# A change to a kernel

A Trainium2 kernel in raw Bass. Each change is traced through the code before it is run; then its result is given, and at the end why.

## The inputs

From the reference program:

~~~python
D_MODEL = 2048
BATCH = 1
SEQ = 256
DEPTH = 1
GLA_W = 3 * D_MODEL // 8
MLSTM_W = 3 * D_MODEL // 8
SGU_W = D_MODEL - GLA_W - MLSTM_W
GLA_HEADS = 4
GLA_DV = GLA_W // GLA_HEADS
GLA_DK = GLA_DV // 2
GLA_GATE_RANK = 16
GLA_GATE_TAU = 16.0
MLSTM_HEADS = 4
MLSTM_DV = MLSTM_W // MLSTM_HEADS
MLSTM_DK = MLSTM_DV // 2
CONV_WIDTH = 4
SGU_GROUPS = 4
SGU_CH = SGU_W // SGU_GROUPS
SGU_BLOCK = 128
REC_CHUNK = 64
D_FF = -(-8 * D_MODEL // 768) * 256
EPS = 1e-6
kernel_name = "hymba_style_gla_mlstm_gmlp_hybrid"
_drawn_inputs = setup_inputs
def setup_inputs(seed: int = 0) -> dict:
    key = jax.random.key(seed)
    ks = jax.random.split(key, 20)
    L, D = DEPTH, D_MODEL
    nrm = lambda k, shape, scale: jax.random.normal(k, shape, jnp.float32) * scale
    p = sum(_proj_sizes())
    gk = GLA_HEADS * GLA_DK
    mk = MLSTM_HEADS * MLSTM_DK
    return {
        "x": nrm(ks[0], (BATCH, SEQ, D), 1.0),
        "norm_mix": 1.0 + nrm(ks[1], (L, D), 0.1),
        "w_in": nrm(ks[2], (L, D, p), D ** -0.5),
        "gla_a2": nrm(ks[3], (L, GLA_GATE_RANK, gk), GLA_GATE_RANK ** -0.5),
        "gla_ab": nrm(ks[4], (L, gk), 0.1),
        "gla_norm": 1.0 + nrm(ks[5], (L, GLA_W), 0.1),
        "ml_conv": nrm(ks[6], (L, CONV_WIDTH, 2 * mk), CONV_WIDTH ** -0.5),
        "ml_ib": nrm(ks[7], (L, MLSTM_HEADS), 0.1),
        "ml_fb": 3.0 + 3.0 * jax.random.uniform(ks[8], (L, MLSTM_HEADS), jnp.float32),
        "ml_norm": 1.0 + nrm(ks[9], (L, MLSTM_W), 0.1),
        "sgu_ln_g": 1.0 + nrm(ks[10], (L, SGU_W), 0.1),
        "sgu_ln_b": nrm(ks[11], (L, SGU_W), 0.1),
        "sgu_w": nrm(ks[12], (L, SGU_GROUPS, SGU_BLOCK, SGU_BLOCK), SGU_BLOCK ** -0.5),
        "sgu_b": 1.0 + nrm(ks[13], (L, SGU_GROUPS, SGU_BLOCK), 0.1),
        "w_out": nrm(ks[14], (L, D, D), D ** -0.5),
        "norm_ffn": 1.0 + nrm(ks[15], (L, D), 0.1),
        "w_gu": nrm(ks[16], (L, D, 2 * D_FF), D ** -0.5),
        "w_down": nrm(ks[17], (L, D_FF, D), D_FF ** -0.5),
        "norm_final": 1.0 + nrm(ks[18], (D,), 0.1),
    }
def setup_inputs(seed=0):
    import zlib
    import numpy as np
    out = dict(_drawn_inputs(seed))
    spreads = {}
    factors = {'gla_ab': 3.929, 'ml_ib': 64.0, 'sgu_ln_b': 2.737}
    for name, (base, spread) in spreads.items():
        noise = np.random.default_rng([zlib.crc32(name.encode()), seed]).standard_normal(out[name].shape)
        drawn = base * np.exp(spread * noise) if base else spread * noise
        out[name] = __import__('jax').numpy.asarray(drawn.astype(out[name].dtype))
    for name, factor in factors.items():
        out[name] = (out[name] * factor).astype(out[name].dtype)
    return out
~~~

## The kernel

This version passes the check below. Parts that the changes do not touch are left out, as marked.

~~~python
from contextlib import ExitStack
import concourse.bass as bass
from concourse import mybir
F32 = mybir.dt.float32
F32R = mybir.dt.float32r
I8 = mybir.dt.int8
ALU = mybir.AluOpType
ACT = mybir.ActivationFunctionType
AX_X = mybir.AxisListType.X
P = 128
D = 2048
T = 256
NB = T // P
H = 4
DV = 192
DK = 96
AW = H * DV
CW = D - 2 * AW
RANK = 16
TAU = 16.0
FF = 5632
EPS = 1e-6
KC = D // P
FC = FF // P
GW = 512
UC = 2
R = 4
# ... lines 28 to 30 left out
MQ, MK, MV, MO, MI, MF = 2320, 2704, 3088, 3856, 4624, 4628
SU, SV = 4632, 5144
IN_GROUPS = [(GQ, GW, 0), (GW, GW, GW), (2048, 272, 2048), (1024, GW, 1024), (1536, GW, 1536),
             (MQ, GW, MQ), (MQ + GW, GW, MQ + GW), (MO + GW, 264, MO + GW),
             (SV, GW, 0), (SU, GW, MQ), (MQ + 1024, GW, MQ + 1024), (MO, GW, MO)]
TOKW = 4632
UPG = KC // UC
UPD = FC // UC
NG_IN, NG_OUT, NG_FF, NG_DN = len(IN_GROUPS), D // GW, FF // GW, D // GW
U_OUT = NG_IN * UPG
U_FF = U_OUT + NG_OUT * UPG
U_DN = U_FF + NG_FF * 2 * UPG
MIX_A, MIX_C, MIX_B = [0, 1, 2], [6, 7], [3, 4, 5]
LEVEL_AT, AT_O_A, AT_OT_A = 38, 70, 82
AT_IF, AT_RAW, AT_MB = 66, 74, 78
CONV_AT = [79, 84, 88, 93]
AT_V, AT_U, AT_LN, AT_MIXED, AT_OT_C = 76, 87, (83, 85), 88, 93
AT_TANH, AT_SC, AT_O_B, AT_OT_B, AT_MO = 95, 96, 99, 103, 100
MIXED_A, MIXED_C, MIXED_B = 6, 10, 16
WARM = 8
LAST = R
START_UNITS = [0, 2, 4, 5]
OUT_ORDER = [(n, k) for n in (0, 1) for k in MIX_A + MIX_C] + [(n, k) for n in (0, 1) for k in MIX_B] \
    + [(n, k) for n in (2, 3) for k in range(UPG)]
OUT_DONE = [U_OUT + max(i for i, (m, _k) in enumerate(OUT_ORDER) if m == n) + 1 for n in range(NG_OUT)]
OUT_AT = [112, 116, 123]
OUT_T_AT = [111, 115, 122]
def hybrid_layer(nc, x, norm_mix, w_in, gla_a2, gla_ab, gla_norm, ml_conv, ml_ib, ml_fb, ml_norm,
                 sgu_ln_g, sgu_ln_b, sgu_w, sgu_b, w_out, norm_ffn, w_gu, w_down, norm_final, out):
    ctx = ExitStack()
    with ctx:
        def sb(name, shape, dt=F32, where=None):
            return (where or ctx).enter_context(nc.sbuf_tensor(name, shape, dt))
        sems = {}
        def sem(name):
            if name not in sems:
                sems[name] = ctx.enter_context(nc.semaphore(name))
            return sems[name]
        raw = sb("raw", [P, R, UC * GW])
        w_hi = sb("w_hi", [P, R, UC * GW], F32R)
        w_lo = sb("w_lo", [P, R, UC * GW], F32R)
        hT_hi = sb("hT_hi", [P, KC, T], F32R)
        hT_lo = sb("hT_lo", [P, KC, T], F32R)
# ... lines 74 to 77 left out
        ss_x, ms_x, rs_x = stat[:, 0:2], stat[:, 2:4], stat[:, 4:6]
# ... lines 79 to 84 left out
        mv_c = stat[:, 78:82]
        rs_c = stat[:, 82:84]
        tot_h, tot_f = stat[:, 84:86], stat[:, 86:88]
        stat_b = sb("stat_b", [P, 72])
        aT = stat_b[:, 0:8]
        mT = stat_b[:, 8:16]
        em = stat_b[:, 16:24]
        den = stat_b[:, 24:32]
        rden = stat_b[:, 32:40]
        ss_b, ms_b, rs_b, fac_b = stat_b[:, 40:48], stat_b[:, 48:56], stat_b[:, 56:64], stat_b[:, 64:72]
        early = ExitStack()
        tok = sb("tok", [P, NB, TOKW], where=early)
        mixT_hi = sb("mixT_hi", [P, KC, T], F32R, early)
# ... lines 98 to 105 left out
        gates = sb("gates", [H, 6, T], where=early)
# ... lines 107 to 125 left out
        x1f = x1[:, :, :].rearrange("p b n -> p (b n)")
        gn_row, mn_row = x1f[:, 0:AW], x1f[:, AW:2 * AW]
        lng_row, lnb_row = x1f[:, 1536:2048], x1f[:, 2048:2560]
        sguw = x1f[:, 2560:3072].rearrange("p (g s) -> p g s", g=H)
        sguT = x1f[:, 3072:3584].rearrange("p (g s) -> p g s", g=H)
        sel = x1f[0:H, 3584:4096].rearrange("p (h n) -> p h n", h=H)
        g_dif = gwork[:, 0:H * T]
        g_q = gwork[:, H * T:H * T + H * T // 2]
        g_tmp = gwork[:, H * T:2 * H * T]
        g_k = gwork[:, 2080:2080 + H * T]
        PAD = T + 4
        def gl_u(b):
            return tok[:, b, GG:GG + GW]
        def gl_v(b):
            return tok[:, b, GV:GV + GW]
# ... lines 141 to 144 left out
        acc = ctx.enter_context(nc.psum_tensor("acc", [P, 4, GW], F32))
        mx = ctx.enter_context(nc.psum_tensor("mx", [P, 4, GW], F32))
        loaded = [sem(f"w_loaded{s}") for s in range(R)]
        hi_ready, lo_ready, unit_used = sem("w_hi_ready"), sem("w_lo_ready"), sem("unit_used")
        def weights(w, row0, c0, width):
            return w[row0:row0 + UC * P, bass.ds(c0, width)].rearrange("(k p) n -> p k n", p=P)
        block = ctx.enter_context(nc.Block())
        @block.sync
        def _(sp):
            def load(w, u, slot, row0, c0, width, first=False):
                if not first:
                    sp.wait_ge(lo_ready, u - R + 1)
                sp.dma_start(raw[:, slot, 0:UC * width].rearrange("p (k n) -> p k n", k=UC),
                             weights(w, row0, c0, width)).then_inc(loaded[slot], 16)
# ... lines 159 to 187 left out
        def _(pool):
            chain = [0]
            def link(ins):
                chain[0] += 1
                ins.then_inc(sem("pool_chain"), 1)
                pool.wait_ge(sem("pool_chain"), chain[0])
            def rsqrt_mean(dst, tmp, total, n, eps, done):
                link(pool.tensor_scalar(tmp, total, 1.0 / n, eps, ALU.mult, ALU.add))
                pool.tensor_tensor(dst, tmp, minus_half[:, 0:dst.shape[1]], ALU.pow).then_inc(done, 1)
            link(pool.memset(ident[:, :], 0.0))
            pool.affine_select(out=ident[:, :], in_=ident[:, :], compare_op=ALU.not_equal, fill=1.0, base=0,
                               pattern=[[-1, P]], channel_multiplier=1).then_inc(sem("ident_ready"), 1)
            link(pool.memset(minus_half, -0.5))
            pool.wait_ge(sem("x_loaded13"), 16)
# ... lines 202 to 208 left out
                             (gn_row, gla_norm.partition_broadcast(P)), (mn_row, ml_norm.partition_broadcast(P)),
                             (lng_row, sgu_ln_g.partition_broadcast(P)), (lnb_row, sgu_ln_b.partition_broadcast(P))):
                pool.dma_start(dst, src).then_inc(sem("small_loaded"), 16)
            link(pool.memset(sel[:, :, :], 0.0))
            pool.affine_select(out=sel[:, :, :], in_=sel[:, :, :], compare_op=ALU.not_equal, fill=1.0, base=0,
                               pattern=[[-1, H], [0, P]], channel_multiplier=1).then_inc(sem("consts"), 1)
            pool.memset(ones[:, :], 1.0).then_inc(sem("consts"), 1)
            link(pool.memset(levels[:, :, :], 1.0))
            for i in range(7):
                half = 64 >> i
                v = levels[:, i, :].rearrange("p (b r) -> p b r", r=2 * half)
# ... lines 220 to 225 left out
                                        pattern=[[2 * half, nb], [0, 2 * half]], channel_multiplier=-1))
            pool.affine_select(out=levels[:, 7, :], in_=levels[:, 7, :], compare_op=ALU.is_equal, fill=0.0, base=0,
                               pattern=[[-1, P]], channel_multiplier=1).then_inc(sem("consts"), 1)
            pool.wait_ge(sem("x_squared"), NB)
            rsqrt_mean(rs_x, ms_x, ss_x, D, EPS, sem("rs_x_ready"))
            pool.wait_ge(sem("rowsT_psum"), 1)
            pool.memset(scA[:, :, :], 0.0).then_inc(sem("consts"), 1)
            pool.memset(scB[:, :, :], 0.0).then_inc(sem("consts"), 1)
            pool.memset(g_k, 0.0).then_inc(sem("consts"), 1)
            pool.wait_ge(sem("sguw_loaded"), 16)
            pool.affine_select(out=sguw, in_=sguw, compare_op=ALU.is_ge, fill=0.0, base=0,
                               pattern=[[0, H], [-1, P]], channel_multiplier=1).then_inc(sem("sguw_tril"), 1)
            pool.wait_ge(sem("gla_squared"), NB * H)
            rsqrt_mean(rs_a, ms_a, ss_a, DV, EPS, sem("rs_a_ready"))
# ... lines 240 to 243 left out
            pool.affine_select(out=scA[:, :, 0:P], in_=scA[:, :, 0:P], compare_op=ALU.is_ge, fill=0.0, base=0,
                               pattern=[[0, H], [1, P]], channel_multiplier=-1).then_inc(sem("ml_causal"), 1)
            pool.affine_select(out=scB[:, :, :], in_=scB[:, :, :], compare_op=ALU.is_ge, fill=0.0, base=0,
                               pattern=[[0, H], [1, P]], channel_multiplier=-1).then_inc(sem("ml_causal"), 1)
            pool.wait_ge(sem("ms_b_ready"), 1)
            rsqrt_mean(rs_b, ms_b, ms_b, 1, EPS, sem("rs_b_ready"))
            pool.wait_ge(sem("mix_lo"), MIXED_B)
            for b in range(NB):
                pool.dma_start(x1[:, b, :], x[b * P:(b + 1) * P, :]).then_inc(sem("x_again"), 16)
            pool.wait_ge(sem("tot_h_ready"), 1)
            rsqrt_mean(rs_h, ms_h, tot_h, D, EPS, sem("rs_h_ready"))
            pool.wait_ge(unit_used, U_FF)
            pool.dma_start(nf_row[:, :], norm_final.partition_broadcast(P)).then_inc(sem("nf_loaded"), 16)
            for b in range(NB):
# ... lines 258 to 260 left out
        def _(act):
            act.wait_ge(sem("ident_ready"), 1)
            act.activation(stat[:, 88:89], ident[:, 0:1], ACT.Copy).then_inc(sem("table_warm"), 1)
            def high(u, slot, width, uses, fresh=False):
                act.wait_ge(loaded[slot], uses)
                if not fresh:
                    act.wait_ge(unit_used, u - R + 1)
                act.activation(w_hi[:, slot, 0:UC * width], raw[:, slot, 0:UC * width], ACT.Copy)\
                   .then_inc(hi_ready, 1)
            def transposed_high(bank, c, dst, scale, done):
                for i in range(2):
                    act.activation(dst[:, c + i, :], mx[:, bank, i * T:(i + 1) * T], ACT.Copy, scale=scale(c + i))\
                       .then_inc(done, 1)
            def mix_high(batch, bank, c):
                act.wait_ge(sem("mixT_psum"), batch + 1)
                transposed_high(bank, c, mixT_hi, lambda _c: 0.5, sem("mix_hi"))
# ... lines 277 to 280 left out
                    act.wait_ge(sem("rs_x_ready"), 1)
# ... lines 282 to 289 left out
            def softplus(buf, done):
                act.activation(buf, buf, ACT.Exp, scale=-1.0).then_inc(done, 1)
                act.wait_ge(done, 1)
                act.activation(buf, buf, ACT.Ln, bias=1.0).then_inc(done, 1)
            def squares(start, v0, ss, done):
                act.wait_ge(start, 1)
                for b in range(NB):
                    for h in range(H):
                        act.activation(tok[:, b, v0 + h * DV:v0 + (h + 1) * DV],
                                       mx[:, 2 * b + h // 2, (h % 2) * DV:(h % 2 + 1) * DV], ACT.Square,
                                       accum_out=ss[:, b * H + h:b * H + h + 1]).then_inc(done, 1)
            def out_squares(n):
                for b in range(NB):
                    act.wait_ge(sem("residual_added"), 2 * n + b + 1)
                    act.activation(scA[:, 0:2, :].rearrange("p h t -> p (h t)"), x1[:, b, n * GW:(n + 1) * GW],
                                   ACT.Square, accum_out=ss_h[:, b * NG_OUT + n:b * NG_OUT + n + 1])\
                       .then_inc(sem("h_squared"), 1)
                    act.wait_ge(sem("h_squared"), 2 * n + b + 1)
            def out_high(n):
                act.wait_ge(sem("x1T_psum"), n + 1)
                for i in range(2):
                    transposed_high((n % 2) * 2 + i, 4 * n + 2 * i, hT_hi, lambda c: cols[:, KC + c:KC + c + 1],
                                    sem("h2T_hi_ready"))
# ... lines 313 to 319 left out
            for u in range(R, U_FF):
# ... lines 321 to 324 left out
                if u in (5, 6):
                    b = u - 5
                    act.activation(junk, xin[:, b, :], ACT.Square, accum_out=ss_x[:, b:b + 1])\
                       .then_inc(sem("x_squared"), 1)
                    act.wait_ge(sem("x_squared"), b + 1)
                if u == 19:
                    act.wait_ge(sem("sguT_psum"), 1)
# ... lines 332 to 358 left out
                if u == AT_RAW + 4:
                    act.wait_ge(sem("ml_raw_psum"), 1)
                    act.wait_ge(sem("ml_pad"), 1)
                    act.activation(mraw[:, 0:H, 3:3 + T], mx[0:DK, 0:2, :].rearrange("p k (h t) -> p (k h) t", t=T),
                                   ACT.Copy).then_inc(sem("ml_q_raw"), 1)
                if u == AT_MB + 4:
                    act.wait_ge(sem("ml_dif"), 2 * H + 1)
                    act.activation(scA[:, :, :], scA[:, :, :], ACT.Exp, scale=-1.0).then_inc(sem("ml_exp"), 1)
                    act.activation(scB[:, :, :], scB[:, :, :], ACT.Exp, scale=-1.0).then_inc(sem("ml_exp"), 1)
                    act.activation(em, mT, ACT.Exp, scale=-1.0).then_inc(sem("ml_em"), 1)
                if u == AT_TANH:
                    act.wait_ge(sem("ml_conv_done"), 8)
# ... lines 371 to 392 left out
                        act.activation(tok[:, b, MQ:MQ + AW], tok[:, b, MO:MO + AW], ACT.Tanh, scale=0.5)\
                           .then_inc(sem("ml_gate_tanh"), 1)
                if u == AT_O_B + 3:
                    squares(sem("ml_o"), MV, ss_b, sem("ml_squared"))
                if u == AT_OT_B + 4:
                    for i in range(3):
                        mix_high(5 + i, i, 6 + 2 * i)
# ... lines 400 to 404 left out
            def gate_tanh(used, gates_read=None):
                act.wait_ge(unit_used, used)
                if gates_read is not None:
                    act.wait_ge(sem("act_ready"), gates_read)
                for b in range(NB):
                    act.activation(gate_s[:, b, :], acc[:, b, :], ACT.Tanh, scale=half_rs_h[:, b:b + 1])\
                       .then_inc(sem("gate_tanh"), 1)
            def act_high(groups, c):
                act.wait_ge(sem("actT_psum"), groups)
                act.activation(actT_hi[:, bass.ds(c, 4), :].rearrange("p c t -> p (c t)"),
                               mx[:, 0:2, :].rearrange("p k n -> p (k n)"), ACT.Copy).then_inc(sem("act_hi"), 1)
            def gate_up(j, peeled):
                for k in range(2 * UPG):
# ... lines 418 to 431 left out
            def down_squares(n):
                for b in range(NB):
                    act.wait_ge(sem("residual_added"), 2 * NG_OUT + 2 * n + b + 1)
                    act.activation(gate_s[:, 0, :], x1[:, b, n * GW:(n + 1) * GW], ACT.Square,
                                   accum_out=ss_f[:, b * NG_DN + n:b * NG_DN + n + 1]).then_inc(sem("f_squared"), 1)
                    act.wait_ge(sem("f_squared"), 2 * n + b + 1)
# ... lines 438 to 453 left out
        def _(dve):
            chain = [0]
            def step(ins):
                chain[0] += 1
                ins.then_inc(sem("dve_chain"), 1)
            def settle():
                dve.wait_ge(sem("dve_chain"), chain[0])
            def low(u, slot, width):
                dve.wait_ge(hi_ready, u + 1)
                dve.tensor_tensor(w_lo[:, slot, 0:UC * width], raw[:, slot, 0:UC * width],
                                  w_hi[:, slot, 0:UC * width].bitcast(F32), ALU.subtract).then_inc(lo_ready, 1)
            def transposed_low(bank, c, hi, lo, scale, done):
                for i in range(2):
                    dve.scalar_tensor_tensor(out=lo[:, c + i, :], in0=mx[:, bank, i * T:(i + 1) * T], scalar=scale(c + i),
                                             in1=hi[:, c + i, :].bitcast(F32), op0=ALU.mult, op1=ALU.subtract)\
                       .then_inc(done, 1)
            def mix_low(batch, bank, c):
                dve.wait_ge(sem("mix_hi"), 2 * (batch + 1))
                transposed_low(bank, c, mixT_hi, mixT_lo, lambda _c: 0.5, sem("mix_lo"))
            dve.wait_ge(sem("colsT_psum"), 1)
            dve.tensor_copy(cols[:, 0:KC], acc[:, 2, 0:KC]).then_inc(sem("cols_ready"), 1)
            for b in range(KC // 2):
                dve.wait_ge(sem("hT_hi_ready"), 2 * (b + 1))
# ... lines 477 to 480 left out
            def gla_logsig():
                dve.wait_ge(sem("gla_pre_psum"), 1)
                dve.wait_ge(sem("rowsT_read"), 2)
                for h in range(H):
                    step(dve.tensor_scalar(cum[:, h, :], mx[0:DK, 2 + h // 2, (h % 2) * T:(h % 2 + 1) * T],
                                           cols96[:, h:h + 1], None, ALU.add))
                settle()
                step(dve.tensor_scalar(g_tmp, cumf, 0.0, None, ALU.min))
                settle()
                dve.scalar_tensor_tensor(out=g_dif, in0=g_tmp, scalar=-2.0, in1=cumf, op0=ALU.mult, op1=ALU.add)\
                   .then_inc(sem("gla_abs"), 1)
            def gla_cumulate():
                dve.wait_ge(sem("gla_sp"), 2)
                dve.wait_ge(sem("consts"), 6)
                step(dve.tensor_tensor(g_tmp, g_tmp, g_dif, ALU.subtract))
                settle()
                for h in range(H):
                    step(dve.tensor_tensor_scan(cum[:, h, :], ones[0:DK, :], g_tmp[:, h * T:(h + 1) * T], 0.0,
                                                ALU.mult, ALU.add))
                settle()
# ... lines 501 to 513 left out
            def gla_products(i):
                half = P >> i
                dve.wait_ge(sem("gla_decay"), i + 1)
                if i > 0:
                    dve.wait_ge(sem("gla_lev_psum"), i + 1)
                d, q, k, g = (t.rearrange("p (n a r) -> p n a r", a=2, r=half) for t in (g_dif, qTf, kTf, g_k))
                dve.tensor_tensor(g_q.rearrange("p (n r) -> p n r", r=half), q[:, :, 1, :], d[:, :, 1, :], ALU.mult)\
                   .then_inc(sem("gla_prod"), 1)
                dve.tensor_tensor(g[:, :, 0, :], k[:, :, 0, :], d[:, :, 0, :], ALU.mult).then_inc(sem("gla_prod"), 1)
# ... lines 523 to 535 left out
            def out_add(n):
                dve.wait_ge(unit_used, OUT_DONE[n])
                dve.wait_ge(sem("x_again"), 16 * NB)
                for b in range(NB):
                    dst = x1[:, b, n * GW:(n + 1) * GW]
                    dve.tensor_tensor(dst, acc[:, 2 * (n % 2) + b, :], dst, ALU.add).then_inc(sem("residual_added"), 1)
            def out_low(n):
                for i in range(2):
                    dve.wait_ge(sem("h2T_hi_ready"), 4 * n + 2 * i + 2)
                    transposed_low((n % 2) * 2 + i, 4 * n + 2 * i, hT_hi, hT_lo, lambda c: cols[:, KC + c:KC + c + 1],
                                   sem("h2T_lo_ready"))
            for u in range(R, U_FF):
# ... lines 548 to 555 left out
                    dve.tensor_copy(kTf, mx[0:DK, 2:4, :].rearrange("p k n -> p (k n)")).then_inc(sem("gla_kT"), 1)
                if u == 28:
                    dve.wait_ge(sem("gla_lev_psum"), 1)
                    dve.wait_ge(sem("consts"), 6)
                    for b, dst in enumerate((scA[:, :, 0:P], scB[:, :, :])):
                        dve.copy_predicated(dst, levels[:, 7, :].unsqueeze(1).to_broadcast([P, H, P]),
                                            mx[:, b, :].rearrange("p (h t) -> p h t", h=H))\
# ... lines 563 to 612 left out
                if u == AT_IF + 5:
# ... lines 614 to 621 left out
                    settle()
                    dve.tensor_tensor(gates[:, 1, :], gates[:, 4, :], gates[:, 3, :], ALU.add).then_inc(sem("ml_m"), 1)
                if u == AT_RAW + 3:
                    dve.wait_ge(sem("gla_lev_psum"), 9)
                    dve.memset(mraw[:, :, 0:3], 0.0).then_inc(sem("ml_pad"), 1)
                if u == AT_RAW + 4:
                    dve.wait_ge(sem("ml_raw_psum"), 1)
                    dve.tensor_copy(mraw[:, H:2 * H, 3:3 + T], mx[0:DK, 2:4, :].rearrange("p k (h t) -> p (k h) t", t=T))\
                       .then_inc(sem("ml_k_raw"), 1)
                if u in CONV_AT:
                    dve.wait_ge(sem("ml_q_raw"), 1)
                    dve.wait_ge(sem("ml_k_raw"), 1)
                    pair = [(c, (qT if c < H else kT)[:, c % H, :]) for c in (2 * CONV_AT.index(u), 2 * CONV_AT.index(u) + 1)]
                    for c, dst in pair:
                        step(dve.tensor_scalar(dst, mraw[:, c, 0:T], cols96[:, H + c:H + c + 1], None, ALU.mult))
                    for tap in range(1, 4):
                        for c, dst in pair:
                            dve.wait_ge(sem("dve_chain"), chain[0] - 1 if tap < 3 or c % 2 == 0 else chain[0])
                            w = cols96[:, H + 8 * tap + c:H + 8 * tap + c + 1]
                            ins = dve.scalar_tensor_tensor(out=dst, in0=mraw[:, c, tap:tap + T], scalar=w, in1=dst,
# ... lines 642 to 648 left out
                        dve.wait_ge(sem("ml_tanh"), i + 1)
                        dve.scalar_tensor_tensor(out=t, in0=gwork[:, i * H * T:(i + 1) * H * T], scalar=1.0, in1=t,
                                                 op0=ALU.add, op1=ALU.mult).then_inc(sem("ml_qk"), 1)
                if u == AT_MB + 4:
                    dve.wait_ge(sem("ml_mb_psum"), 1)
                    dve.tensor_copy(stat_b[:, 0:16], mx[:, 0, 0:16]).then_inc(sem("ml_dif"), 1)
                    dve.wait_ge(sem("ml_dif"), 1)
                    for h in range(H):
                        mb = mx[:, 2 + h // 2, (h % 2) * T:(h % 2 + 1) * T]
                        dve.tensor_scalar(scA[:, h, :], mb, aT[:, h:h + 1], 0.0, ALU.subtract, ALU.max)\
                           .then_inc(sem("ml_dif"), 1)
                        dve.tensor_scalar(scB[:, h, :], mb[:, P:T], aT[:, H + h:H + h + 1], 0.0, ALU.subtract, ALU.max)\
                           .then_inc(sem("ml_dif"), 1)
                for at, buf, col, name in ((AT_V, gl_v, 0, "v"), (AT_U, gl_u, MQ, "u")):
                    for b in range(NB):
# ... lines 664 to 714 left out
                        dve.scalar_tensor_tensor(out=tok[:, b, MO:MO + AW], in0=tok[:, b, MQ:MQ + AW], scalar=1.0,
                                                 in1=mn_row, op0=ALU.add, op1=ALU.mult).then_inc(sem("ml_gate"), 1)
                if u == AT_O_B + 3:
                    dve.wait_ge(sem("ml_squared"), NB * H)
                    dve.wait_ge(sem("ml_em"), 1)
                    dview = den.rearrange("p (k h) -> p k h", h=2)
                    step(dve.tensor_copy(dview, mx[:, :, 2 * DV:2 * DV + 2]))
                    settle()
                    step(dve.scalar_tensor_tensor(out=rden, in0=den, scalar=-1.0, in1=den, op0=ALU.mult, op1=ALU.max))
                    settle()
                    step(dve.tensor_tensor(rden, rden, em, ALU.max))
                    settle()
                    step(dve.reciprocal(rden, rden))
                    settle()
                    step(dve.tensor_tensor(ms_b, ss_b, rden, ALU.mult))
                    settle()
                    step(dve.tensor_tensor(ms_b, ms_b, rden, ALU.mult))
                    settle()
                    dve.tensor_scalar(ms_b, ms_b, 1.0 / DV, None, ALU.mult).then_inc(sem("ms_b_ready"), 1)
                    dve.wait_ge(sem("rs_b_ready"), 1)
                    step(dve.tensor_tensor(fac_b, rden, rs_b, ALU.mult))
                    settle()
                    dve.wait_ge(sem("ml_gate"), NB)
# ... lines 738 to 751 left out
            def gated(tanhs):
                for b in range(NB):
                    dve.wait_ge(sem("gate_tanh"), tanhs + b + 1)
                    dve.scalar_tensor_tensor(out=gate_s[:, b, :], in0=gate_s[:, b, :], scalar=1.0, in1=acc[:, b, :],
                                             op0=ALU.add, op1=ALU.mult).then_inc(sem("gate_used"), 1)
            def activate(used, gates_done, transposed=None):
                dve.wait_ge(unit_used, used)
                dve.wait_ge(sem("gate_used"), gates_done)
                if transposed is not None:
                    dve.wait_ge(sem("actT_psum"), transposed)
                for b in range(NB):
                    dve.scalar_tensor_tensor(out=act_tok[:, b, :], in0=acc[:, 2 + b, :], scalar=half_rs2_h[:, b:b + 1],
                                             in1=gate_s[:, b, :], op0=ALU.mult, op1=ALU.mult)\
                       .then_inc(sem("act_ready"), 1)
            def act_low(groups, c):
                dve.wait_ge(sem("act_hi"), groups)
                d = bass.ds(c, 4)
                dve.tensor_tensor(actT_lo[:, d, :].rearrange("p c t -> p (c t)"), mx[:, 0:2, :].rearrange("p k n -> p (k n)"),
                                  actT_hi[:, d, :].rearrange("p c t -> p (c t)").bitcast(F32), ALU.subtract)\
                   .then_inc(sem("act_lo"), 1)
# ... lines 772 to 798 left out
            def down_add(n, b):
                if n == NG_DN - 1 and b == 0:
                    dve.wait_ge(sem("last_block0"), 1)
                else:
                    dve.wait_ge(unit_used, U_DN + (n + 1) * UPD)
                dst = x1[:, b, n * GW:(n + 1) * GW]
                dve.tensor_tensor(dst, acc[:, 2 * (n % 2) + b, :], dst, ALU.add).then_inc(sem("residual_added"), 1)
            def norm_row(n, b):
                dve.wait_ge(sem("f_squared"), 2 * n + b + 1)
                dve.wait_ge(sem("nf_loaded"), 16)
                y = x1[:, b, n * GW:(n + 1) * GW]
                dve.tensor_tensor(y, y, nf_row[:, n * GW:(n + 1) * GW], ALU.mult).then_inc(sem("nf_times"), 1)
# ... lines 811 to 837 left out
        def _(pe):
            def transpose(dst, src, n):
                return pe.transpose(dst, src, ident[0:n, 0:n])
            def unit_block(b, slot, width, hi, lo, c, bank, first, last):
                for i in range(UC):
                    o = acc[:, bank + b, 0:width]
                    tb = slice(b * P, (b + 1) * P)
                    wh, wl = (w[:, slot, i * width:(i + 1) * width] for w in (w_hi, w_lo))
                    pe.matmul(o, hi[:, c + i, tb], wh, start=first and i == 0, stop=False)
                    pe.matmul(o, hi[:, c + i, tb], wl, start=False, stop=False)
                    ins = pe.matmul(o, lo[:, c + i, tb], wh, start=False, stop=last and i == UC - 1)
                return ins
            def unit(u, slot, *rest):
                pe.wait_ge(lo_ready, u + 1)
                for b in range(NB):
                    ins = unit_block(b, slot, *rest)
                ins.then_inc(unit_used, 1)
            pe.wait_ge(sem("ident_ready"), 1)
            def x_transposed(b):
                if b >= 4:
                    pe.wait_ge(sem("hT_lo_ready"), 2 * (b - 3))
                for t in range(NB):
                    if b % 2 == 0:
                        pe.wait_ge(sem(f"x_loaded{t}{b // 2}"), 16)
                    for i in range(2):
                        c = 2 * b + i
                        ins = transpose(mx[:, b % 4, i * T + t * P:i * T + (t + 1) * P], xin[:, t, c * P:(c + 1) * P], P)
                ins.then_inc(sem("xT_psum"), 1)
            for _ in range(WARM):
                pe.matmul(acc[:, 3, 0:P], ident[:, :], ident[:, :], start=True, stop=True)
            pe.wait_ge(sem("norm_loaded"), 16)
            transpose(acc[:, 2, 0:KC], rowsN, KC).then_inc(sem("colsT_psum"), 1)
            for b in range(4):
                x_transposed(b)
            def heads_transposed(q0, k0, done):
                for s, c0 in enumerate((q0, k0)):
                    for h in range(H):
                        for b in range(NB):
                            ins = transpose(mx[0:DK, 2 * s + h // 2, (h % 2) * T + b * P:(h % 2) * T + (b + 1) * P],
                                            tok[:, b, c0 + h * DK:c0 + (h + 1) * DK], P)
                ins.then_inc(done, 1)
            def scores(q, k, bank):
                for b in range(NB):
                    for h in range(H):
                        at = slice(h * T + b * P, h * T + (b + 1) * P)
                        ins = pe.matmul(mx[:, bank + b, h * P:(h + 1) * P], k[:, at], q[:, at], start=True, stop=True)
                return ins
            def attend(v0, with_den):
                for b in range(NB):
                    for h in range(H):
                        bank = 2 * b + h // 2
                        for lo, width, is_den in (((h % 2) * DV, DV, False), (2 * DV + h % 2, 1, True)):
                            if is_den and not with_den:
                                continue
                            o = mx[:, bank, lo:lo + width]
                            terms = [(scA[:, h, b * P:(b + 1) * P], 0)] + ([(scB[:, h, :], 1)] if b else [])
                            for n, (s, kb) in enumerate(terms):
                                v = ones[:, 0:1] if is_den else tok[:, kb, v0 + h * DV:v0 + (h + 1) * DV]
                                ins = pe.matmul(o, s, v, start=n == 0, stop=n == len(terms) - 1)
                return ins
            def mixed_transposed(banks, columns):
                for bank, c0 in zip(banks, columns):
                    for i in range(2):
                        for b in range(NB):
                            ins = transpose(mx[:, bank, i * T + b * P:i * T + (b + 1) * P],
                                            tok[:, b, c0 + i * P:c0 + (i + 1) * P], P)
                    ins.then_inc(sem("mixT_psum"), 1)
            def x1_transposed(n):
                pe.wait_ge(sem("residual_added"), 2 * (n + 1))
                if n < 2:
                    pe.wait_ge(sem("mix_lo"), MIXED_B)
                else:
                    pe.wait_ge(sem("h2T_lo_ready"), 4 * (n - 1))
                for i in range(4):
                    for b in range(NB):
                        c = 4 * n + i
                        ins = transpose(mx[:, (n % 2) * 2 + i // 2, (i % 2) * T + b * P:(i % 2) * T + (b + 1) * P],
                                        x1[:, b, c * P:(c + 1) * P], P)
                ins.then_inc(sem("x1T_psum"), 1)
            for u in range(U_FF):
                g, k = divmod(u, UPG)
                if g < NG_IN:
                    if g == 0:
                        pe.wait_ge(sem("hT_lo_ready"), UC * (k + 1))
                    if g >= 2 and k == 0:
                        pe.wait_ge(sem("in_out"), 2 * (g - 1))
                    unit(u, u % R, IN_GROUPS[g][1], hT_hi, hT_lo, UC * k, 2 * (g % 2), k == 0, k == UPG - 1)
                else:
                    i = u - U_OUT
                    n, k = OUT_ORDER[i]
                    done = [q for m, q in OUT_ORDER[:i] if m == n]
                    if not done:
                        if n < 2:
                            pe.wait_ge(sem("in_out"), 2 * (NG_IN - 1 + n))
                        else:
                            pe.wait_ge(sem("residual_added"), 2 * (n - 1))
                    pe.wait_ge(sem("mix_lo"), MIXED_A if k in MIX_A else MIXED_C if k in MIX_C else MIXED_B)
                    unit(u, u % R, GW, mixT_hi, mixT_lo, UC * k, 2 * (n % 2), not done, len(done) == UPG - 1)
                if u < 2:
# ... lines 937 to 986 left out
                if u == AT_O_A:
                    pe.wait_ge(sem("gla_pick"), 2 + 1 + 14)
                    pe.wait_ge(sem("ml_abs"), 1)
                    pe.wait_ge(sem("in_out"), 8)
                    attend(GV, False).then_inc(sem("gla_o"), 1)
                if u == AT_OT_A:
                    pe.wait_ge(sem("ml_dif"), 2 * H + 1)
                    mixed_transposed((0, 1, 2), (GG, GG + T, GG + 2 * T))
                if u == AT_IF:
                    pe.wait_ge(sem("in_out"), 16)
# ... lines 997 to 1004 left out
                if u == AT_MIXED:
                    pe.wait_ge(sem("sgu_v"), NB)
                    pe.wait_ge(sem("mix_lo"), MIXED_A)
                    for b in range(NB):
                        for h in range(H):
                            ins = pe.matmul(mx[:, b, h * P:(h + 1) * P], sguT[:, h, :], tok[:, b, h * P:(h + 1) * P],
                                            start=True, stop=True)
                    ins.then_inc(sem("sgu_psum"), 1)
                if u == AT_MB:
                    pe.wait_ge(sem("ml_m"), 1)
                    pe.wait_ge(sem("ml_q_raw"), 1)
                    pe.wait_ge(sem("ml_k_raw"), 1)
                    for h in range(H):
                        ins = pe.matmul(mx[:, 2 + h // 2, (h % 2) * T:(h % 2 + 1) * T], sel[:, h, :], gates[:, 3, :],
                                        start=True, stop=True)
                    for s, row in enumerate((5, 1)):
                        for b in range(NB):
                            ins = transpose(mx[:, 0, s * 8 + b * H:s * 8 + (b + 1) * H], gates[:, row, b * P:(b + 1) * P], H)
                    ins.then_inc(sem("ml_mb_psum"), 1)
                if u == AT_OT_C:
                    pe.wait_ge(sem("sgu_out"), NB * H)
                    pe.wait_ge(sem("ml_dif"), 1)
                    mixed_transposed((0, 1), (MQ, MQ + T))
                if u == AT_SC:
                    pe.wait_ge(sem("ml_qk"), 2)
                    pe.wait_ge(sem("ml_dif"), 2 * H + 1)
                    pe.wait_ge(sem("mix_lo"), MIXED_C)
                    for h in range(H):
                        pe.matmul(mx[:, 2 + h // 2, (h % 2) * T:(h % 2 + 1) * T], kTf[:, h * T:h * T + P],
# ... lines 1034 to 1038 left out
                if u == AT_O_B:
                    pe.wait_ge(sem("ml_scored"), 2)
                    pe.wait_ge(sem("in_out"), 22)
                    attend(MV, True).then_inc(sem("ml_o"), 1)
                if u == AT_OT_B:
                    pe.wait_ge(sem("ml_out"), NB * H)
# ... lines 1045 to 1048 left out
            def act_transposed(ready, banks_read=None):
                pe.wait_ge(sem("act_ready"), ready)
                if banks_read is not None:
                    pe.wait_ge(sem("act_lo"), banks_read)
                for i in range(4):
                    for b in range(NB):
                        ins = transpose(mx[:, i // 2, (i % 2) * T + b * P:(i % 2) * T + (b + 1) * P],
                                        act_tok[:, b, i * P:(i + 1) * P], P)
                ins.then_inc(sem("actT_psum"), 1)
            def gate_up(j, peeled, after_first=False):
                for k in range(2 * UPG):
                    if k == 0 and not peeled:
# ... lines 1061 to 1104 left out
_INS = ['x', 'norm_mix', 'w_in', 'gla_a2', 'gla_ab', 'gla_norm', 'ml_conv', 'ml_ib', 'ml_fb', 'ml_norm',
        'sgu_ln_g', 'sgu_ln_b', 'sgu_w', 'sgu_b', 'w_out', 'norm_ffn', 'w_gu', 'w_down', 'norm_final']
def kernel(**inputs):
# ... lines 1108 to 1112 left out
    for name in _INS:
# ... lines 1114 to 1117 left out
        args.append(nc.dram_tensor(f"in_{name}", a.shape, mybir.dt.from_np(a.dtype), kind="ExternalInput").ap())
    out = nc.dram_tensor("y", (T, D), F32, kind="ExternalOutput").ap()
# ... lines 1120 to 1123 left out
~~~

## The check

Each version is built for the chip and then run in the instruction-level simulator with its race detector on. The run must end, and the outputs must be finite and agree with the reference within bounds. A version can fail by a data race, a semaphore race, a deadlock, NaN or inf, wrong values, a read of memory that it has not written, or a refusal by the build. The simulator fills memory that was never written with NaN and refuses most reads of bytes that still belong to an earlier tile.

## Change 1, to the kernel above

~~~diff
--- before.py
+++ after.py
@@ -42,7 +42,7 @@
 U_DN = U_FF + NG_FF * 2 * UPG
 MIX_A, MIX_C, MIX_B = [0, 1, 2], [6, 7], [3, 4, 5]
 LEVEL_AT, AT_O_A, AT_OT_A = 38, 70, 82
-AT_IF, AT_RAW, AT_MB = 66, 74, 78
+AT_IF, AT_RAW, AT_AM, AT_MB = 66, 74, 78, 87
 CONV_AT = [79, 84, 88, 93]
 AT_V, AT_U, AT_LN, AT_MIXED, AT_OT_C = 76, 87, (83, 85), 88, 93
 AT_TANH, AT_SC, AT_O_B, AT_OT_B, AT_MO = 95, 96, 99, 103, 100
@@ -85,13 +85,14 @@
         mv_c = stat[:, 78:82]
         rs_c = stat[:, 82:84]
         tot_h, tot_f = stat[:, 84:86], stat[:, 86:88]
-        stat_b = sb("stat_b", [P, 72])
+        stat_b = sb("stat_b", [P, 80])
         aT = stat_b[:, 0:8]
         mT = stat_b[:, 8:16]
-        em = stat_b[:, 16:24]
-        den = stat_b[:, 24:32]
-        rden = stat_b[:, 32:40]
-        ss_b, ms_b, rs_b, fac_b = stat_b[:, 40:48], stat_b[:, 48:56], stat_b[:, 56:64], stat_b[:, 64:72]
+        maxT = stat_b[:, 16:24]
+        em = stat_b[:, 24:32]
+        den = stat_b[:, 32:40]
+        rden = stat_b[:, 40:48]
+        ss_b, ms_b, rs_b, fac_b = stat_b[:, 48:56], stat_b[:, 56:64], stat_b[:, 64:72], stat_b[:, 72:80]
         early = ExitStack()
         tok = sb("tok", [P, NB, TOKW], where=early)
         mixT_hi = sb("mixT_hi", [P, KC, T], F32R, early)
@@ -128,7 +129,6 @@
         lng_row, lnb_row = x1f[:, 1536:2048], x1f[:, 2048:2560]
         sguw = x1f[:, 2560:3072].rearrange("p (g s) -> p g s", g=H)
         sguT = x1f[:, 3072:3584].rearrange("p (g s) -> p g s", g=H)
-        sel = x1f[0:H, 3584:4096].rearrange("p (h n) -> p h n", h=H)
         g_dif = gwork[:, 0:H * T]
         g_q = gwork[:, H * T:H * T + H * T // 2]
         g_tmp = gwork[:, H * T:2 * H * T]
@@ -209,10 +209,9 @@
                              (gn_row, gla_norm.partition_broadcast(P)), (mn_row, ml_norm.partition_broadcast(P)),
                              (lng_row, sgu_ln_g.partition_broadcast(P)), (lnb_row, sgu_ln_b.partition_broadcast(P))):
                 pool.dma_start(dst, src).then_inc(sem("small_loaded"), 16)
-            link(pool.memset(sel[:, :, :], 0.0))
-            pool.affine_select(out=sel[:, :, :], in_=sel[:, :, :], compare_op=ALU.not_equal, fill=1.0, base=0,
-                               pattern=[[-1, H], [0, P]], channel_multiplier=1).then_inc(sem("consts"), 1)
             pool.memset(ones[:, :], 1.0).then_inc(sem("consts"), 1)
+            pool.wait_ge(sem("x_squared"), NB)
+            rsqrt_mean(rs_x, ms_x, ss_x, D, EPS, sem("rs_x_ready"))
             link(pool.memset(levels[:, :, :], 1.0))
             for i in range(7):
                 half = 64 >> i
@@ -226,8 +225,6 @@
                                         pattern=[[2 * half, nb], [0, 2 * half]], channel_multiplier=-1))
             pool.affine_select(out=levels[:, 7, :], in_=levels[:, 7, :], compare_op=ALU.is_equal, fill=0.0, base=0,
                                pattern=[[-1, P]], channel_multiplier=1).then_inc(sem("consts"), 1)
-            pool.wait_ge(sem("x_squared"), NB)
-            rsqrt_mean(rs_x, ms_x, ss_x, D, EPS, sem("rs_x_ready"))
             pool.wait_ge(sem("rowsT_psum"), 1)
             pool.memset(scA[:, :, :], 0.0).then_inc(sem("consts"), 1)
             pool.memset(scB[:, :, :], 0.0).then_inc(sem("consts"), 1)
@@ -362,7 +359,8 @@
                     act.activation(mraw[:, 0:H, 3:3 + T], mx[0:DK, 0:2, :].rearrange("p k (h t) -> p (k h) t", t=T),
                                    ACT.Copy).then_inc(sem("ml_q_raw"), 1)
                 if u == AT_MB + 4:
-                    act.wait_ge(sem("ml_dif"), 2 * H + 1)
+                    act.wait_ge(sem("ml_dif"), 2 * H)
+                    act.wait_ge(sem("ml_am"), 1)
                     act.activation(scA[:, :, :], scA[:, :, :], ACT.Exp, scale=-1.0).then_inc(sem("ml_exp"), 1)
                     act.activation(scB[:, :, :], scB[:, :, :], ACT.Exp, scale=-1.0).then_inc(sem("ml_exp"), 1)
                     act.activation(em, mT, ACT.Exp, scale=-1.0).then_inc(sem("ml_em"), 1)
@@ -393,6 +391,9 @@
                         act.activation(tok[:, b, MQ:MQ + AW], tok[:, b, MO:MO + AW], ACT.Tanh, scale=0.5)\
                            .then_inc(sem("ml_gate_tanh"), 1)
                 if u == AT_O_B + 3:
+                    act.wait_ge(sem("ml_o"), 1)
+                    act.activation(den.rearrange("p (k h) -> p k h", h=2), mx[:, :, 2 * DV:2 * DV + 2], ACT.Copy)\
+                       .then_inc(sem("ml_den"), 1)
                     squares(sem("ml_o"), MV, ss_b, sem("ml_squared"))
                 if u == AT_OT_B + 4:
                     for i in range(3):
@@ -491,7 +492,7 @@
                    .then_inc(sem("gla_abs"), 1)
             def gla_cumulate():
                 dve.wait_ge(sem("gla_sp"), 2)
-                dve.wait_ge(sem("consts"), 6)
+                dve.wait_ge(sem("consts"), 5)
                 step(dve.tensor_tensor(g_tmp, g_tmp, g_dif, ALU.subtract))
                 settle()
                 for h in range(H):
@@ -556,7 +557,7 @@
                     dve.tensor_copy(kTf, mx[0:DK, 2:4, :].rearrange("p k n -> p (k n)")).then_inc(sem("gla_kT"), 1)
                 if u == 28:
                     dve.wait_ge(sem("gla_lev_psum"), 1)
-                    dve.wait_ge(sem("consts"), 6)
+                    dve.wait_ge(sem("consts"), 5)
                     for b, dst in enumerate((scA[:, :, 0:P], scB[:, :, :])):
                         dve.copy_predicated(dst, levels[:, 7, :].unsqueeze(1).to_broadcast([P, H, P]),
                                             mx[:, b, :].rearrange("p (h t) -> p h t", h=H))\
@@ -649,10 +650,12 @@
                         dve.wait_ge(sem("ml_tanh"), i + 1)
                         dve.scalar_tensor_tensor(out=t, in0=gwork[:, i * H * T:(i + 1) * H * T], scalar=1.0, in1=t,
                                                  op0=ALU.add, op1=ALU.mult).then_inc(sem("ml_qk"), 1)
+                if u == AT_AM + 4:
+                    dve.wait_ge(sem("ml_am_psum"), 1)
+                    dve.tensor_copy(stat_b[:, 0:24], mx[:, 3, 0:24]).then_inc(sem("ml_am"), 1)
                 if u == AT_MB + 4:
                     dve.wait_ge(sem("ml_mb_psum"), 1)
-                    dve.tensor_copy(stat_b[:, 0:16], mx[:, 0, 0:16]).then_inc(sem("ml_dif"), 1)
-                    dve.wait_ge(sem("ml_dif"), 1)
+                    dve.wait_ge(sem("ml_am"), 1)
                     for h in range(H):
                         mb = mx[:, 2 + h // 2, (h % 2) * T:(h % 2 + 1) * T]
                         dve.tensor_scalar(scA[:, h, :], mb, aT[:, h:h + 1], 0.0, ALU.subtract, ALU.max)\
@@ -715,22 +718,21 @@
                         dve.scalar_tensor_tensor(out=tok[:, b, MO:MO + AW], in0=tok[:, b, MQ:MQ + AW], scalar=1.0,
                                                  in1=mn_row, op0=ALU.add, op1=ALU.mult).then_inc(sem("ml_gate"), 1)
                 if u == AT_O_B + 3:
+                    dve.wait_ge(sem("ml_den"), 1)
+                    dve.wait_ge(sem("ml_em"), 1)
+                    step(dve.scalar_tensor_tensor(out=rden, in0=den, scalar=-1.0, in1=den, op0=ALU.mult, op1=ALU.max))
+                    settle()
+                    step(dve.tensor_tensor(rden, rden, em, ALU.max))
+                    settle()
+                    step(dve.reciprocal(rden, rden))
+                    settle()
                     dve.wait_ge(sem("ml_squared"), NB * H)
-                    dve.wait_ge(sem("ml_em"), 1)
-                    dview = den.rearrange("p (k h) -> p k h", h=2)
-                    step(dve.tensor_copy(dview, mx[:, :, 2 * DV:2 * DV + 2]))
-                    settle()
-                    step(dve.scalar_tensor_tensor(out=rden, in0=den, scalar=-1.0, in1=den, op0=ALU.mult, op1=ALU.max))
-                    settle()
-                    step(dve.tensor_tensor(rden, rden, em, ALU.max))
-                    settle()
-                    step(dve.reciprocal(rden, rden))
-                    settle()
                     step(dve.tensor_tensor(ms_b, ss_b, rden, ALU.mult))
                     settle()
                     step(dve.tensor_tensor(ms_b, ms_b, rden, ALU.mult))
                     settle()
                     dve.tensor_scalar(ms_b, ms_b, 1.0 / DV, None, ALU.mult).then_inc(sem("ms_b_ready"), 1)
+                if u == AT_O_B + 4:
                     dve.wait_ge(sem("rs_b_ready"), 1)
                     step(dve.tensor_tensor(fac_b, rden, rs_b, ALU.mult))
                     settle()
@@ -852,6 +854,17 @@
                 for b in range(NB):
                     ins = unit_block(b, slot, *rest)
                 ins.then_inc(unit_used, 1)
+            def first_unit():
+                chunks = [(acc[:, b, 0:GW], i, slice(b * P, (b + 1) * P)) for b in range(NB) for i in range(UC)]
+                pe.wait_ge(hi_ready, 1)
+                for o, i, tb in chunks:
+                    wh = w_hi[:, 0, i * GW:(i + 1) * GW]
+                    pe.matmul(o, hT_hi[:, i, tb], wh, start=i == 0, stop=False)
+                    pe.matmul(o, hT_lo[:, i, tb], wh, start=False, stop=False)
+                pe.wait_ge(lo_ready, 1)
+                for o, i, tb in chunks:
+                    ins = pe.matmul(o, hT_hi[:, i, tb], w_lo[:, 0, i * GW:(i + 1) * GW], start=False, stop=False)
+                ins.then_inc(unit_used, 1)
             pe.wait_ge(sem("ident_ready"), 1)
             def x_transposed(b):
                 if b >= 4:
@@ -921,7 +934,10 @@
                         pe.wait_ge(sem("hT_lo_ready"), UC * (k + 1))
                     if g >= 2 and k == 0:
                         pe.wait_ge(sem("in_out"), 2 * (g - 1))
-                    unit(u, u % R, IN_GROUPS[g][1], hT_hi, hT_lo, UC * k, 2 * (g % 2), k == 0, k == UPG - 1)
+                    if u == 0:
+                        first_unit()
+                    else:
+                        unit(u, u % R, IN_GROUPS[g][1], hT_hi, hT_lo, UC * k, 2 * (g % 2), k == 0, k == UPG - 1)
                 else:
                     i = u - U_OUT
                     n, k = OUT_ORDER[i]
@@ -990,7 +1006,8 @@
                     pe.wait_ge(sem("in_out"), 8)
                     attend(GV, False).then_inc(sem("gla_o"), 1)
                 if u == AT_OT_A:
-                    pe.wait_ge(sem("ml_dif"), 2 * H + 1)
+                    pe.wait_ge(sem("ml_q_raw"), 1)
+                    pe.wait_ge(sem("ml_k_raw"), 1)
                     mixed_transposed((0, 1, 2), (GG, GG + T, GG + 2 * T))
                 if u == AT_IF:
                     pe.wait_ge(sem("in_out"), 16)
@@ -1010,24 +1027,28 @@
                             ins = pe.matmul(mx[:, b, h * P:(h + 1) * P], sguT[:, h, :], tok[:, b, h * P:(h + 1) * P],
                                             start=True, stop=True)
                     ins.then_inc(sem("sgu_psum"), 1)
+                if u == AT_AM:
+                    pe.wait_ge(sem("ml_m"), 1)
+                    pe.wait_ge(sem("ml_k_raw"), 1)
+                    for s, row in enumerate((5, 1, 3)):
+                        for b in range(NB):
+                            ins = transpose(mx[:, 3, s * 8 + b * H:s * 8 + (b + 1) * H], gates[:, row, b * P:(b + 1) * P], H)
+                    ins.then_inc(sem("ml_am_psum"), 1)
                 if u == AT_MB:
-                    pe.wait_ge(sem("ml_m"), 1)
-                    pe.wait_ge(sem("ml_q_raw"), 1)
-                    pe.wait_ge(sem("ml_k_raw"), 1)
+                    pe.wait_ge(sem("ml_am"), 1)
+                    pe.wait_ge(sem("mix_lo"), MIXED_A)
                     for h in range(H):
-                        ins = pe.matmul(mx[:, 2 + h // 2, (h % 2) * T:(h % 2 + 1) * T], sel[:, h, :], gates[:, 3, :],
-                                        start=True, stop=True)
-                    for s, row in enumerate((5, 1)):
                         for b in range(NB):
-                            ins = transpose(mx[:, 0, s * 8 + b * H:s * 8 + (b + 1) * H], gates[:, row, b * P:(b + 1) * P], H)
+                            at = (h % 2) * T + b * P
+                            ins = transpose(mx[:, 2 + h // 2, at:at + P],
+                                            maxT[:, b * H + h:b * H + h + 1].to_broadcast([P, P]), P)
                     ins.then_inc(sem("ml_mb_psum"), 1)
                 if u == AT_OT_C:
                     pe.wait_ge(sem("sgu_out"), NB * H)
-                    pe.wait_ge(sem("ml_dif"), 1)
                     mixed_transposed((0, 1), (MQ, MQ + T))
                 if u == AT_SC:
                     pe.wait_ge(sem("ml_qk"), 2)
-                    pe.wait_ge(sem("ml_dif"), 2 * H + 1)
+                    pe.wait_ge(sem("ml_dif"), 2 * H)
                     pe.wait_ge(sem("mix_lo"), MIXED_C)
                     for h in range(H):
                         pe.matmul(mx[:, 2 + h // 2, (h % 2) * T:(h % 2 + 1) * T], kTf[:, h * T:h * T + P],
~~~

### Trace

1. Hunks in order.
 - Constants: `AT_AM` = 78 is new and `AT_MB` moves from 78 to 87.
 - `stat_b` grows from 72 to 80 columns; `maxT` takes 16:24, and `em`, `den`, `rden`, `ss_b` to `fac_b` shift by 8.
 - `sel` and its two Pool instructions go; `consts` loses one increment, and two waits go from 6 to 5.
 - Pool computes `rs_x` before `levels`.
 - ACT at `AT_MB + 4` waits `ml_dif` 8 and `ml_am` 1.
 - ACT at u = 102 copies `den` out of `mx` and increments `ml_den`.
 - DVE: new copy into `stat_b[:, 0:24]` at u = 82; `ml_dif` loses its first increment; the normaliser waits `ml_den`, and its tail moves to u = 103.
 - PE: `first_unit` for u = 0; new waits at `AT_OT_A`; new `AT_AM` block in `mx` bank 3; `AT_MB` becomes broadcast transposes into banks 2 and 3; `AT_OT_C` and `AT_SC` waits change.

2. Does `consts` still reach 5 with the right meaning? The increments are now ones 1, levels 2, scA 3, scB 4, g_k 5. Previously sel came first, giving 6. Both printed waits of 5 cover `g_k`, the last. A `consts` wait in left-out lines cannot be seen.

3. Can Pool hang on the earlier `x_squared` wait? ACT produces it at u = 5 and 6. `high(6)` needs `unit_used` 3. PE units 0 to 2 need `hT_lo_ready`, `hi_ready` and `lo_ready`, none of them fed by `levels`. The small DMAs and `ident` are issued before the wait. PE's lines after `if u < 2:` are partly left out, but their row transposes need loaded data, which Pool issues earlier. `minus_half` is linked, and `ms_x` is linked before the `pow`. The following `link(pool.memset(levels...))` touches other bytes than the unlinked `pow`. No cycle appears in the printed lines.

4. `sel` had one printed reader, the matmul at `AT_MB`, and that is removed. No printed name is left dangling.

5. `first_unit`, by hand: chunks are (b0,i0), (b0,i1), (b1,i0), (b1,i1), on acc banks 0, 0, 1, 1. `start=i == 0` fires on the first matmul in each bank, and the later ones accumulate. The Trainium skill's PSUM page says `first_mm` clears only its own bank, so bank 1's start leaves bank 0 alone. The terms are hi*wh, lo*wh, hi*wl, the same three as `unit_block`. Stop is False in both forms, since k = 0 is not the last. Is each operand written? `hT_lo_ready` 2 is waited before, and `transposed_low` reads `hT_hi` after its own wait. `w_hi` slot 0 is covered by `hi_ready` 1, since `low(u)` with `hi_ready, u + 1` fixes unit 0 as first. `w_lo` is covered by `lo_ready` 1. The one `unit_used` increment is on the last matmul, and matmuls complete in order. The warm-up uses bank 3 and `colsT` bank 2. Sound.

6. `AT_AM`, after unit 78: it writes `mx[:, 3, 0:24]`. Who used bank 3 last? The k half of the raw heads, banks 2 and 3, read by DVE with `ml_k_raw`; that is waited. ACT's q read is on banks 0 and 1, so skipping `ml_q_raw` costs nothing here. The `gates` rows 5, 1 and 3 are complete: row 1 carries `ml_m`, row 3 is its input behind `settle()`, and row 5 was already read under the same `ml_m` wait. Columns: s=0 gives 0:8 (aT), s=1 gives 8:16 (mT), s=2 gives 16:24 (maxT), each at b*H+h. The names match.

7. DVE at u = 82 waits `ml_am_psum` and copies 24 columns. PE at u = 82 meanwhile writes banks 0, 1 and 2 at `AT_OT_A`. Could that collide with DVE's read of bank 3? Different banks do not. Banks 0 and 1 are freed by `ml_q_raw`, bank 2 by `ml_k_raw`.

8. `AT_OT_A` formerly waited `ml_dif` 9, which also sat behind DVE's GLA output into `tok` GG. Does the new wait still order that? `ml_k_raw` is a DVE increment at u = 78, after the raw-head transposes at 74 had overwritten all four `mx` banks holding the attend result of 70. Those transposes had to wait for DVE's read of these banks; that wait is left out. The B side shows the pattern, `ml_out` counted NB*H on the output instructions. The GLA output therefore precedes by PE's own earlier wait, as far as the printed lines can show.

9. `AT_MB`, after unit 87: it writes banks 2 and 3. Bank 3's reader is the copy with `ml_am`, waited. Bank 2's readers are ACT mix_high and DVE mix_low of batch 2, and `mix_lo` 6 comes after both. Will `mix_lo` 6 arrive? PE transposed at 82, and the matching high and low steps lie near u = 86. `unit_used` is 88 after unit 87, so ACT and DVE can run to u = 91. Sound.

10. Values: `maxT[:, b*H+h]` at partition t is gates[h,3,b*P+t]. The transpose of its [P,P] broadcast gives out[i,t] = maxT[t], on every row i. It lands at (h%2)*T+b*P in bank 2+h//2, which `mb` reads. Is a zero-step free operand legal? Partitions come from dim 0 with one-row step, and the zero step here is an element step along the partition, which the skill's SBUF page does not forbid. Size 128x128 fp32, with fp32 output in PSUM, fits.

11. `AT_MIXED`, after unit 88, writes banks 0 and 1 after `mix_lo` 6; DVE at 91 reads banks 2 and 3. `AT_OT_C` drops `ml_dif` 1, which guarded the old bank 0 read of aT. That read is now in bank 3, and `sgu_out` 8 guards banks 0 and 1. `AT_SC` waits `ml_dif` 8: four heads times two, all reads of banks 2 and 3. The count matches the new total.

12. DVE at 91: the `aT` scalar is read after `ml_am` 1, so the same-engine read-after-write has a semaphore. ACT at 91 waits `ml_dif` 8 for scA and scB, and `ml_am` for `mT`. Could DVE and ACT wait on each other at u = 91? DVE's block waits only for PE and its own copy; PE's block needs only u = 86 work. No cycle. Scores use scA and scB after `ml_exp` and Pool's masks; PE's last reader of scA was the attend at 70. Whether a left-out block borrows scA between 82 and 91 cannot be told.

13. `den`: ACT waits `ml_o`, then reads `mx[:, :, 384:386]` into [P,4,2]. Index 2*(2b+h//2)+h%2 = 4b+h agrees with `em`. DVE waits `ml_den` and `ml_em`, and no longer touches `mx` beside ACT's squares until after `ml_squared` 8. `rden` is settled before `ms_b`. PSUM reading by ACT is legal.

14. Tail at u = 103: PE after unit 103 waits `ml_out`. DVE's `low(103)` needs `hi_ready` 104, thus `unit_used` 100, already reachable. `ms_b_ready` is issued at 102, Pool answers with `rs_b_ready`, and DVE resumes. PE is not needed for that, whichever side of the block `low` stands. `ml_gate` was reached before the old u = 102 block, so it is there at 103.

15. `stat_b` growth is 32 bytes per partition, and the total cannot be formed. Slices 48:56, 56:64, 64:72, 72:80 do not overlap and end at 80.

16. No fault is found. The riskiest new access is the bank 2 and 3 rewrite at `AT_MB`, closed by `pe.wait_ge(sem("ml_am"), 1)` with `pe.wait_ge(sem("mix_lo"), MIXED_A)`. Next is the weaker `AT_OT_A` wait, whose `tok` ordering rests partly on a left-out line. The forecast is a pass.

Verdict before the run: it passes the check (chance of passing: 86 in 100).

### Result

The version passed the check.

## Why change 1 passed

A near version failed with a data race:

~~~text
PsumBankConflict: PSUM bank conflict (core 0): DVE READ(mx) and the earlier Activation READ(mx) both use PSUM bank 4, partitions 0-31, and nothing orders them: the earlier instruction is Activation instruction #198 and engine DVE is only synchronized with Activation instructions through #196.
Prior Instruction I-1221 : ACT Activation out=[dt.float32@tok_set+3280:[[9264, 128], [1, 192]], dt.float32@stat_b_set+49:[[80, 128], [1, 1]]] in=[dt.float32@mx_set+192:[[2048, 128], [1, 192]], 0, 1, 0] func=ActivationFunctionType.Square  update:S[ml_squared]++1
[cut]
~~~

From that version to this one:

~~~diff
--- before.py
+++ after.py
@@ -392,4 +392,7 @@
                            .then_inc(sem("ml_gate_tanh"), 1)
                 if u == AT_O_B + 3:
+                    act.wait_ge(sem("ml_o"), 1)
+                    act.activation(den.rearrange("p (k h) -> p k h", h=2), mx[:, :, 2 * DV:2 * DV + 2], ACT.Copy)\
+                       .then_inc(sem("ml_den"), 1)
                     squares(sem("ml_o"), MV, ss_b, sem("ml_squared"))
                 if u == AT_OT_B + 4:
@@ -716,9 +719,6 @@
                                                  in1=mn_row, op0=ALU.add, op1=ALU.mult).then_inc(sem("ml_gate"), 1)
                 if u == AT_O_B + 3:
-                    dve.wait_ge(sem("ml_o"), 1)
+                    dve.wait_ge(sem("ml_den"), 1)
                     dve.wait_ge(sem("ml_em"), 1)
-                    dview = den.rearrange("p (k h) -> p k h", h=2)
-                    step(dve.tensor_copy(dview, mx[:, :, 2 * DV:2 * DV + 2]))
-                    settle()
                     step(dve.scalar_tensor_tensor(out=rden, in0=den, scalar=-1.0, in1=den, op0=ALU.mult, op1=ALU.max))
                     settle()
~~~

The place most easily broken is the denominator read at `u == AT_O_B + 3`. ACT's `squares` walks all four `mx` banks there, and columns 384:386 of the same banks hold the denominators.

The near version let DVE start after `dve.wait_ge(sem("ml_o"), 1)` and read those columns with `step(dve.tensor_copy(dview, mx[:, :, 2 * DV:2 * DV + 2]))`. `ml_o` orders DVE behind PE's matmuls, not behind ACT's squares. The message names the pair's other side: the Square reading `mx_set+192` (b = 0, h = 1) and writing `stat_b_set+49`, which is `ss_b` column 1. Bank 4 is `mx` bank 0, since `acc` has four banks. The DVE instruction is likely that `tensor_copy`.

The columns are disjoint and both are reads. The message shows that the checker counts the bank, and the Trainium skill's PSUM page says the same: a ScalarE read against a VectorE read on one bank and quadrant collides.

Here ACT copies `den` itself, ahead of its squares on its own queue, and DVE's `dve.wait_ge(sem("ml_den"), 1)` leads only to `stat_b` operands. DVE therefore has no `mx` read beside the squares. In the earlier passing kernel, `dve.wait_ge(sem("ml_squared"), NB * H)` stood before the `tensor_copy` and protected it.

The trace in hindsight. Step 13 decided it: it saw that DVE "no longer touches `mx` beside ACT's squares", which is exactly what the near version got wrong. Step 16 ranked the `AT_MB` rewrite as riskiest, and no run shown tests that ranking. Steps 3, 8, 9 and 12 rested partly on left-out lines: PE's early work, its wait before the raw-head transposes, the batch of `mix_high` and `mix_low` near u = 86, and any borrower of `scA`. The pass settles those doubts for the simulator. On a chip the version was not run.

To carry over. When a wait on another engine's PSUM pass is moved later to start work sooner, check whether any read moved ahead of it touches the same banks, even read against read at other columns. Letting the engine that already walks those banks make the small copy first removes the pair.
